# A change to a kernel

A Trainium2 kernel in raw Bass. Each change is traced through the code before it is run; then its result is given, and at the end why.

## The inputs

From the reference program:

~~~python
D_MODEL = 1024
BATCH = 1
SEQ = 1024
DEPTH = 1
DEC_BATCH = 8
DEC_SEQ = 1
PAST_LEN = 1024
PAGE_SIZE = 128
DA_HEADS = 4
DA_QK_DIM = 64
DA_V_DIM = 2 * DA_QK_DIM
FX_HEADS = 8
FX_DIM = 64
DA_Q_COLS = DA_HEADS * 2 * DA_QK_DIM
DA_K_COLS = DA_HEADS * 2 * DA_QK_DIM
DA_V_COLS = DA_HEADS * DA_V_DIM
FX_COLS = FX_HEADS * FX_DIM
D_IN = DA_Q_COLS + DA_K_COLS + DA_V_COLS + 3 * FX_COLS + FX_HEADS
MIX_WIDTH = DA_HEADS * DA_V_DIM + FX_HEADS * FX_DIM
D_FF = 2816
CONV_W = 3
ROPE_THETA = 10000.0
Q_BLOCK = 128
NORM_EPS = 1e-6
kernel_name = "hymba_diff_fox_convffn_step"
_drawn_inputs = setup_inputs
def setup_inputs(seed: int = 0) -> dict:
    key = jax.random.key(seed)
    ks = iter(jax.random.split(key, 40))
    f32 = jnp.float32
    nrm = lambda shape, s=1.0: jax.random.normal(next(ks), shape, f32) * s
    n_pages = PAST_LEN // PAGE_SIZE
    n_pool = (DEC_BATCH * n_pages * 5) // 4
    perm = jax.random.permutation(next(ks), n_pool)[:DEC_BATCH * n_pages]
    page_table = perm.reshape(DEC_BATCH, n_pages).astype(jnp.int32)
    return {
        "x_prompt": nrm((BATCH, SEQ, D_MODEL)),
        "x_sample": nrm((DEC_BATCH, DEC_SEQ, D_MODEL)),
        "cache_diff_k": nrm((DEPTH, n_pool, PAGE_SIZE, DA_HEADS, 2 * DA_QK_DIM)),
        "cache_diff_v": nrm((DEPTH, n_pool, PAGE_SIZE, DA_HEADS, DA_V_DIM)),
        "cache_fox_k": nrm((DEPTH, n_pool, PAGE_SIZE, FX_HEADS, FX_DIM)),
        "cache_fox_v": nrm((DEPTH, n_pool, PAGE_SIZE, FX_HEADS, FX_DIM)),
        "cache_fox_logf": jax.nn.log_sigmoid(3.0 + nrm((DEPTH, n_pool, PAGE_SIZE, FX_HEADS))),
        "state_ffn_conv": nrm((DEPTH, DEC_BATCH, CONV_W - 1, D_FF)),
        "page_table": page_table,
        "attn_pre_g": 1.0 + nrm((DEPTH, D_MODEL), 0.02),
        "w_in": nrm((DEPTH, D_MODEL, D_IN), D_MODEL ** -0.5),
        "b_f": 3.0 + nrm((DEPTH, FX_HEADS), 0.1),
        "lam_q1": nrm((DEPTH, DA_QK_DIM), 0.1),
        "lam_k1": nrm((DEPTH, DA_QK_DIM), 0.1),
        "lam_q2": nrm((DEPTH, DA_QK_DIM), 0.1),
        "lam_k2": nrm((DEPTH, DA_QK_DIM), 0.1),
        "subln_g": 1.0 + nrm((DEPTH, DA_V_DIM), 0.02),
        "w_o": nrm((DEPTH, MIX_WIDTH, D_MODEL), MIX_WIDTH ** -0.5),
        "attn_post_g": 1.0 + nrm((DEPTH, D_MODEL), 0.02),
        "ffn_pre_g": 1.0 + nrm((DEPTH, D_MODEL), 0.02),
        "w_gate": nrm((DEPTH, D_MODEL, D_FF), D_MODEL ** -0.5),
        "w_up": nrm((DEPTH, D_MODEL, D_FF), D_MODEL ** -0.5),
        "conv_w": nrm((DEPTH, CONV_W, D_FF), CONV_W ** -0.5),
        "conv_b": nrm((DEPTH, D_FF), 0.02),
        "w_down": nrm((DEPTH, D_FF, D_MODEL), D_FF ** -0.5),
        "ffn_post_g": 1.0 + nrm((DEPTH, D_MODEL), 0.02),
    }
def setup_inputs(seed=0):
    import zlib
    import numpy as np
    out = dict(_drawn_inputs(seed))
    spreads = {}
    factors = {'lam_q2': 8.0,
     'subln_g': 3.59,
     'attn_post_g': 3.51,
     'ffn_pre_g': 2.781,
     'conv_b': 5.025,
     'ffn_post_g': 16.997,
     'cache_fox_logf': 2.99}
    for name, (base, spread) in spreads.items():
        noise = np.random.default_rng([zlib.crc32(name.encode()), seed]).standard_normal(out[name].shape)
        drawn = base * np.exp(spread * noise) if base else spread * noise
        out[name] = __import__('jax').numpy.asarray(drawn.astype(out[name].dtype))
    for name, factor in factors.items():
        out[name] = (out[name] * factor).astype(out[name].dtype)
    return out
~~~

## The kernel

This version passes the check below. Parts that the changes do not touch are left out, as marked.

~~~python
import math
from contextlib import ExitStack
import numpy as np
import concourse.bass as bass
from concourse import mybir
F32 = mybir.dt.float32
F32R = mybir.dt.float32r
BF16 = mybir.dt.bfloat16
I32 = mybir.dt.int32
ALU = mybir.AluOpType
ACT = mybir.ActivationFunctionType
AX = mybir.AxisListType.X
P = 128
D = 1024
KC = D // P
SEQ = 1024
NT = SEQ // P
DB = 8
TOK = SEQ + DB
THIRD = TOK // 3
PAGES = 8
PAST = PAGES * P
NPOOL = DB * PAGES * 5 // 4
MAPS = 8
HD = 64
GRP = MAPS * HD
# ... lines 27 to 33 left out
LO_ROW = 32
# ... lines 35 to 41 left out
def shape_constants():
# ... lines 43 to 56 left out
    half = HD // 2
# ... lines 58 to 61 left out
        at = C_ROPE + t * P
# ... lines 63 to 65 left out
    for h in range(MAPS):
        c[h, C_SELH + h * P:C_SELH + (h + 1) * P] = 1.0
        c[LO_ROW + h, C_SELH + h * P:C_SELH + (h + 1) * P] = 1.0
    return c
class Place:
    def __init__(self, nc, base):
        self.nc, self.base, self.n, self.made = nc, base, 0, {}
    def at(self, off, name, cols, dt=F32):
        assert off + (2 if dt == BF16 else 4) * cols <= 212800, (name, off + 4 * cols)
        key = (off, name, cols, dt)
        if key not in self.made:
            self.made[key] = self._make(off, name, cols, dt)
        return self.made[key]
    def _make(self, off, name, cols, dt):
        self.n += 1
        return self.nc.alloc_sbuf_tensor_at(f"{name}_{self.n}", [P, cols], dt, offset=self.base + off)
def view(tensor, **dims):
    names = list(dims)
    return tensor[:, :].rearrange("p (%s) -> p %s" % (" ".join(names), " ".join(names)),
                             **{n: dims[n] for n in names[:-1]})
HT_BYTES = 4 * KC * TOK
R_HI, R_LO = 0, HT_BYTES
R_ID = 2 * HT_BYTES + 512
R_SMALL = R_ID + 512
R_F = R_SMALL + 256
R_PT = R_F + 864
R_OS = R_SMALL + 1408
# ... lines 93 to 98 stand in the diff
    ht_hi = view(place.at(R_HI, "ht_hi", KC * TOK, F32R), k=KC, t=TOK)
    ht_lo = view(place.at(R_LO, "ht_lo", KC * TOK, F32R), k=KC, t=TOK)
    ht_hi_f = ht_hi.bitcast(F32)
    ident = place.at(R_ID, "ident", P)
    o = R_FREE
    w_hi = view(place.at(o, "w_hi", 2 * KC * GRP, F32R), s=2, k=KC, n=GRP); o += 8 * KC * GRP
    w_lo = view(place.at(o, "w_lo", 2 * KC * GRP, F32R), s=2, k=KC, n=GRP); o += 8 * KC * GRP
    RAW = 3
    raw = view(place.at(o, "w_raw", RAW * 2 * GRP), s=RAW, k=2, n=GRP); o += 4 * RAW * 2 * GRP
# ... lines 108 to 111 left out
    hsp = view(place.at(o, "h_sample", KC * P, F32R), k=KC, m=P); o += 4 * KC * P
    assert o == R_ZS
# ... lines 114 to 116 left out
    x_sb = view(place.at(o, "x", 2 * D), s=2, n=D)
    xn = place.at(o + 8 * D, "xn", D)
    g_bc = place.at(o + 12 * D, "g_bc", D); o += 4 * KP * 2 * GRP
    assert o == R_SCORES
# ... lines 121 to 123 left out
    ssq, ms, rstd, expo, b_f = (small[:, 9 * n:9 * n + 9] for n in range(5))
    b_f = b_f[:, 0:MAPS]
    f_sb = place.at(R_F, "f_tmp", 3 * (NT + 1) * MAPS)
    junk = scores
# ... lines 128 to 130 left out
    sem = lambda n: io["ctx"].enter_context(nc.semaphore("a_" + n))
    consts_in, ssq_done, ms_done, rstd_done = map(sem, ["consts_in", "ssq_done", "ms_done", "rstd_done"])
    x_in = [sem("x_in0"), sem("x_in1")]
    xn_done, tr_done, hi_done, lo_done = map(sem, ["xn_done", "tr_done", "hi_done", "lo_done"])
    raw_in = [sem(f"raw_in{s}") for s in range(RAW)]
    w_hi_done, w_lo_done, proj_done, evac, rope_step = map(sem, ["w_hi_done", "w_lo_done", "proj_done", "evac", "rope_step"])
    z_done, z_copy = map(sem, ["z_done", "z_copy"])
    stored = [sem("stored0"), sem("stored1")]
    zs_stored, qs_stored = map(sem, ["zs_stored", "qs_stored"])
    qbc_in = [sem("qbc_in0"), sem("qbc_in1")]
    kp_in = [sem(f"kp_in{s}") for s in range(KP)]
    mult_done, red_done, zeroed = map(sem, ["mult_done", "red_done", "zeroed"])
    lf_in = sem("lf_in")
    lf = view(place.at(R_LF, "lf_pages", DB * PAGES * MAPS), g=DB * PAGES, h=MAPS)
    f_in, wf_done, f_done, f_step, f_stored = map(sem, ["f_in", "wf_done", "f_done", "f_step", "f_stored"])
    PS = io["PS"]
# ... lines 147 to 149 left out
    NS = NT + 1
# ... lines 151 to 160 left out
    per = (DB * PAGES + 3 * NS - 1) // (3 * NS)
    for n in range(DB * PAGES):
        pages_at.setdefault((PG0 + n // per // NS, n // per % NS), []).append(n)
    with nc.Block() as block:
        @block.sync
        def _(sp):
# ... lines 167 to 172 left out
            def load_x(t):
# ... lines 174 to 176 left out
                src = io["x"][t * P:t * P + P, :] if t < NT else io["xs"]
# ... lines 178 to 220 left out
        def _(pool):
# ... lines 222 to 241 left out
        def _(act):
# ... lines 243 to 248 left out
            def hi_part(t):
                n = P if t < NT else DB
                for half in range(2):
                    act.wait_ge(tr_done, 2 * t + half + 1)
                    src = PS[:, 4 + 2 * (t % 2) + half, 0:4 * n].rearrange("p (k n) -> p k n", n=n)
# ... lines 254 to 419 left out
        def _(pe):
# ... lines 421 to 441 left out
            for j, (i, t) in enumerate(steps):
# ... lines 443 to 448 left out
                parts = ([(ht_hi, w_hi), (ht_hi, w_lo), (ht_lo, w_hi)] if t < NT else [(hsp, w_hi), (hsp, w_lo)])
# ... lines 450 to 455 left out
def decode(nc, io, place):
# ... lines 457 to 481 left out
    cols = place.at(o, "cols", 16); o += 64
# ... lines 483 to 485 left out
    PS = io["PS"]
# ... lines 487 to 489 left out
    sem = lambda n: io["ctx"].enter_context(nc.semaphore("d_" + n))
    consts_in, zeroed, v_step, fb_done, mt_done, nm_done, e_done, lc_done = map(
        sem, ["consts_in", "zeroed", "v_step", "fb_done", "mt_done", "nm_done", "e_done", "lc_done"])
# ... lines 493 to 496 left out
    with nc.Block() as block:
        @block.sync
        def _(sp):
# ... lines 500 to 510 left out
        def _(pool):
            pool.memset(epad[:, :, :, :], 0.0).then_inc(zeroed, 1)
        @block.scalar
        def _(act):
# ... lines 515 to 525 left out
        def _(dve):
# ... lines 527 to 565 left out
            for k in range(2):
                nb = negm[:, :].rearrange("p (k b n m) -> p k b n m", k=2, b=DB, n=1)[:, k].to_broadcast([P, DB, PAGES, MAPS])
# ... lines 568 to 578 left out
            dve.wait_ge(zeroed, 1)
# ... lines 580 to 592 left out
        def _(pe):
            pe.wait_ge(consts_in, 80)
# ... lines 595 to 600 left out
            pe.matmul(FB.rearrange("p (b n m) -> p b n m", b=DB, m=MAPS), ones[0:DB, :],
                      lfpad[0:DB, :].rearrange("p (b n m) -> p b n m", b=DB, n=1).to_broadcast([DB, DB, PAGES, MAPS]),
# ... lines 603 to 612 left out
            for k, g in enumerate((VA, VF)):
# ... lines 614 to 618 left out
                    ins = pe.matmul(DOUT[k * HD:(k + 1) * HD, :], epad[:, k, g, :], vpage[:, g % VP, k * GRP:(k + 1) * GRP],
                                    start=False, stop=(g == DB * PAGES - 1), skip_group_check=True)
                ins.then_inc(v_used, 1)
            pe.wait_ge(v_step, io["D_GATED"])
# ... lines 623 to 628 stand in the diff
    neg_lam = small[:, 50:51]
    f_sb = place.at(R_F, "f_tmp", 3 * (NT + 1) * MAPS)
    o = 0
    ks = view(place.at(o, "k_split", 4 * SEQ, F32R), s=2, m=2, n=SEQ); o += 16 * SEQ
    qh = view(place.at(o, "q_hi", 4 * SEQ, F32R), s=2, m=2, n=SEQ); o += 16 * SEQ
    ql = view(place.at(o, "q_lo", 4 * SEQ, F32R), s=2, m=2, n=SEQ); o += 16 * SEQ
    vh = view(place.at(o, "v_hi", 2 * NT * P, F32R), s=2, t=NT, n=P); o += 8 * NT * P
    vl = view(place.at(o, "v_lo", 2 * NT * P, F32R), s=2, t=NT, n=P); o += 8 * NT * P
# ... lines 637 to 644 stand in the diff
    ath = view(place.at(o, "a_hi", 4 * SEQ, F32R), s=2, k=NT, q=2 * P); o += 16 * SEQ
    atl = view(place.at(o, "a_lo", 4 * SEQ, F32R), s=2, k=NT, q=2 * P); o += 16 * SEQ
    ot = view(place.at(R_OT, "o_transposed", 2 * P), q=2, n=P)
# ... lines 648 to 652 left out
    assert o <= 212800
# ... lines 654 to 656 left out
    PS = io["PS"]
    sem = lambda n: io["ctx"].enter_context(nc.semaphore("b_" + n))
    load_in = [sem("load_in0"), sem("load_in1")]
# ... lines 660 to 665 stand in the diff
    jobs = [(u, 2 * g + t, maps) for u in range(UNITS) for g in range(NT // 2)
            for maps in ([(0, 1)] if u < 4 else [(0,), (1,)]) for t in range(2)]
    NJ = len(jobs)
    first_job = [8 * u if u < 4 else 32 + 16 * (u - 4) for u in range(UNITS + 1)]
    maps_before = [0]
    for _, _, maps in jobs:
        maps_before.append(maps_before[-1] + len(maps))
    blocks_of = lambda t: [(c, min(4, t + 1 - c)) for c in range(0, t + 1, 4)]
    def prep_at(J):
        u = jobs[J][0]
        n = J - first_job[u]
        if u + 1 == UNITS or (u >= 4 and n % 2):
            return None
        return n if u < 4 else n // 2
    t_end, p_end, nb = [0] * NJ, [8] + [0] * (UNITS - 1), 8
    for J in range(NJ + 1):
        if J < NJ and prep_at(J) is not None:
            nb += 1
            p_end[jobs[J][0] + 1] = nb
        if J >= 1:
            nb += len(blocks_of(jobs[J - 1][1]))
            t_end[J - 1] = nb
# ... lines 688 to 693 left out
    with nc.Block() as block:
        @block.sync
        def _(sp):
            sp.dma_start(craw, io["consts"][:, C_ID:C_ID + 2 * P]).then_inc(consts_in, 16)
            sp.dma_start(selraw, io["consts"][:, C_SELH:C_SELH + MAPS * P]).then_inc(consts_in, 16)
            for u in range(UNITS):
                if u >= 2:
                    sp.wait_ge(t_done, p_end[u - 2])
                    sp.wait_ge(v_ready, u - 1)
                q, qc, k, v, kc = sources(u)
                for m in range(2):
                    for twice in range(2):
                        for dst, src, c in ((kd, k, kc), (qd, q, qc)):
# ... lines 707 to 712 stand in the diff
            pool.memset(ones, 1.0).then_inc(ones_done, 1)
            for G in range(NJ // 2):
                u, t, _ = jobs[2 * G]
                if G >= 2:
                    pool.wait_ge(pv_done, G - 1)
                for x in (ath, atl):
                    pool.memset(x[:, G % 2, t + 1, 0:P].bitcast(F32), 0.0).then_inc(zero_done, 1)
                n = 2 * G - first_job[u]
                if G and n != (4 if u < 4 else 6):
                    continue
                u = u + 1 if G else 0
                if u == UNITS:
                    continue
                pool.wait_ge(v_hi_done, u + 1)
                pool.tensor_tensor(vl[:, u % 2, :, :], vr[:, u % 2, :, :], vh[:, u % 2, :, :].bitcast(F32), ALU.subtract).then_inc(v_ready, 1)
# ... lines 728 to 731 left out
        def _(act):
            b = 0
            act.wait_ge(consts_in, 32)
            act.activation(cid[:, :], craw[:, 0:P], ACT.Copy).then_inc(consts_done, 1)
            act.activation(cmask[:, :], craw[:, P:2 * P], ACT.Copy).then_inc(consts_done, 1)
            act.activation(selh[:, :, :], selraw.rearrange("p (h n) -> p h n", n=P), ACT.Copy).then_inc(consts_done, 1)
            def prep_hi(n, u):
                nonlocal b
                act.wait_ge(t_done, b + 1)
                if n == 0 and u >= 2:
                    act.wait_ge(qk_done, maps_before[first_job[u - 1]])
                act.activation(hi_dst(n, u), PS[:, 4 + b % 3, :], ACT.Copy).then_inc(t_hi, 1)
                b += 1
            def v_hi(u):
# ... lines 746 to 748 left out
                act.activation(vh[:, u % 2, :, :], vr[:, u % 2, :, :], ACT.Copy).then_inc(v_hi_done, 1)
            def evac(G):
                w = P if jobs[2 * G][0] < 4 else HD
                act.wait_ge(pv_done, G + 1)
                if G:
                    act.wait_ge(ot_done, G)
                act.activation(ot[0:w, :, :].rearrange("p q n -> p (q n)"), PS[0:w, 7, 0:2 * P], ACT.Copy).then_inc(pv_copy, 1)
# ... lines 756 to 758 left out
            for J in range(NJ + 3):
                if J < NJ and prep_at(J) is not None:
                    prep_hi(prep_at(J), jobs[J][0] + 1)
                if 1 <= J <= NJ:
                    G, half = divmod(J - 1, 2)
                    for c, nblk in blocks_of(jobs[J - 1][1]):
                        act.wait_ge(t_done, b + 1)
                        if G >= 2:
                            act.wait_ge(pv_done, G - 1)
                        act.activation(ath[:, G % 2, c:c + nblk, half * P:(half + 1) * P],
                                       PS[:, 4 + b % 3, 0:nblk * P].rearrange("p (k q) -> p k q", q=P), ACT.Copy).then_inc(t_hi, 1)
                        b += 1
                if J < NJ:
                    u, t, maps = jobs[J]
                    for m in maps:
# ... lines 774 to 776 left out
                        if J >= 2:
                            act.wait_ge(t_done, t_end[J - 2])
                            if jobs[J - 2][0] < 4:
                                act.wait_ge(a_ready, J - 1)
                        k = m if u < 4 else 0
                        act.activation(probs[:, 2 * (J % 2) + k, 0:n], PS[:, 2 * (M % 2):2 * (M % 2) + 2, :].rearrange("p b c -> p (b c)")[:, 0:n],
                                       ACT.Exp, bias=stat[:, J % 8, k:k + 1], scale=SCALE,
                                       accum_out=stat[:, J % 8, 2 + k:3 + k]).then_inc(exp_done, 1)
                    if J - first_job[u] == 4 and u + 1 < UNITS:
                        v_hi(u + 1)
                if J >= 3 and J % 2:
                    evac((J - 3) // 2)
        @block.vector
        def _(dve):
            b = 0
            steps = [0, 0, 0]
# ... lines 793 to 799 left out
            step(0, cb_step, dve.tensor_tensor_scan(csum, ones, lft, 0.0, ALU.mult, ALU.add))
            step(0, cb_step, dve.tensor_scalar(csum, csum, -1.0 / SCALE, None, ALU.mult))
            step(0, cb_step, dve.tensor_copy(cb[0:MAPS, :], csum))
            step(0, cb_step, dve.tensor_tensor(cb[LO_ROW:LO_ROW + MAPS, :], csum, cb[0:MAPS, :].bitcast(F32), ALU.subtract))
            def prep_lo(n, u):
                nonlocal b
                kind, m, half = prep_batch(n)
                dve.wait_ge(t_hi, b + 1)
                src, cols = PS[:, 4 + b % 3, :], slice(half * 512, (half + 1) * 512)
                if kind == 0:
                    dst = ks[HD:, u % 2, m, cols]
                    dve.tensor_tensor(dst, src[HD:, :], dst.bitcast(F32), ALU.subtract).then_inc(t_lo, 1)
                else:
                    dve.tensor_tensor(ql[:, u % 2, m, cols], src, qh[:, u % 2, m, cols].bitcast(F32), ALU.subtract).then_inc(t_lo, 1)
# ... lines 814 to 816 left out
            def rows_out(G):
# ... lines 818 to 820 left out
                dve.wait_ge(ot_done, G + 1)
                for half in range(2):
                    dve.tensor_scalar(o_all[:, t + half, c:c + w], PS[:, 7, (2 + half) * P:(2 + half) * P + w],
                                      stat[:, (2 * G + half) % 8, 4:5], None, ALU.mult).then_inc(o_done, 1)
            for J in range(NJ + 4):
                if 1 <= J <= NJ and jobs[J - 1][0] < 4:
                    st = stat[:, (J - 1) % 8, :]
# ... lines 828 to 831 left out
                    if J >= 3:
                        dve.wait_ge(t_done, t_end[J - 3])
                    p0 = 2 * ((J - 1) % 2)
                    dve.scalar_tensor_tensor(asum[:, (J - 1) % 2, 0:n], probs[:, p0 + 1, 0:n], st[:, 6:7], probs[:, p0, 0:n],
                                             ALU.mult, ALU.add).then_inc(a_ready, 1)
                if J < NJ:
                    u, t, maps = jobs[J]
                    n = (t + 1) * P
                    for m in maps:
# ... lines 841 to 847 left out
                        dve.tensor_scalar(stat[:, J % 8, k:k + 1], stat[:, J % 8, 6 + k:7 + k], -SCALE, None, ALU.mult).then_inc(max_done, 1)
# ... lines 849 to 851 left out
                if 1 <= J <= NJ:
                    for c, nblk in blocks_of(jobs[J - 1][1]):
                        dve.wait_ge(t_hi, b + 1)
                        G, half = divmod(J - 1, 2)
                        sl = (slice(None), G % 2, slice(c, c + nblk), slice(half * P, (half + 1) * P))
# ... lines 857 to 865 left out
        def _(pe):
# ... lines 867 to 885 left out
            def qk(J):
# ... lines 887 to 890 left out
                for m in maps:
# ... lines 892 to 896 left out
                    rows = slice(t * P, (t + 1) * P)
# ... lines 898 to 909 left out
            def turn(J):
# ... lines 911 to 916 left out
                src = asum[:, J % 2, :] if u < 4 else probs[:, 2 * (J % 2), :]
                for c, nblk in blocks_of(t):
# ... lines 919 to 921 left out
                    ins.then_inc(t_done, 1)
                    b += 1
            def pv(G):
                u, t, maps = jobs[2 * G]
                pe.wait_ge(t_lo, t_end[2 * G + 1])
                pe.wait_ge(zero_done, 2 * G + 2)
                if 2 * G == first_job[u]:
                    pe.wait_ge(v_ready, u + 1)
                if G:
                    pe.wait_ge(o_done, 2 * G)
                w = P if u < 4 else HD
                c = 0 if u < 4 else maps[0] * HD
                for k in range(t + 2):
                    for n, (v, x) in enumerate(((vh, ath), (vh, atl), (vl, ath))):
                        ins = pe.matmul(PS[0:w, 7, 0:2 * P], v[:, u % 2, k, c:c + w], x[:, G % 2, k, :],
                                        start=(k == 0 and n == 0), stop=(k == t + 1 and n == 2))
                ins.then_inc(pv_done, 1)
            def turn_back(G):
                w = P if jobs[2 * G][0] < 4 else HD
                pe.wait_ge(pv_copy, G + 1)
# ... lines 942 to 946 left out
            for J in range(NJ + 4):
                if J < NJ:
# ... lines 949 to 952 left out
                if 1 <= J <= NJ:
# ... lines 954 to 956 left out
                if J >= 3 and J % 2 and J - 3 < NJ:
                    pv((J - 3) // 2)
def merge(nc, io, place):
    ident = place.at(R_ID, "ident", P)
# ... lines 961 to 977 stand in the diff
    st = view(place.at(o, "stat", 32 * 4), k=4, c=32); o += 512
    assert o <= 212800, o
# ... lines 980 to 1014 stand in the diff
                        sp.wait_ge(x2_done, t - 1)
                    src = io["x"][t * P:(t + 1) * P, :] if t < NT else io["xs"]
                    sp.dma_start(xr[0:rows(t), t % 2, :], src).then_inc(x_in[t % 2], 16)
# ... lines 1018 to 1151 stand in the diff
            def turn(t, src):
                nonlocal b
                n = rows(t)
                for half in range(2):
                    if b >= 4:
                        pe.wait_ge(t_lo, b - 3)
                    for k in range(4):
                        c = (4 * half + k) * P
                        ins = pe.transpose(PS[:, 4 + b % 4, k * n:k * n + n], src[:, c:c + P], ident[0:n, 0:n])
                    ins.then_inc(t_done, 1)
# ... lines 1162 to 1182 stand in the diff
                    turn(t - 1, h[0:rows(t - 1), :])
def ffn(nc, io, place):
    ident = place.at(R_ID, "ident", P)
    ht_hi = view(place.at(R_HI, "ht_hi", KC * TOK, F32R), k=KC, t=TOK)
    ht_lo = view(place.at(R_LO, "ht_lo", KC * TOK, F32R), k=KC, t=TOK)
    o = R_OS
    acc = view(place.at(o, "acc", KC * TOK), d=KC, t=TOK)
    rows_in = place.at(o, "rows_in", FF); o += 4 * KC * TOK
    a_hi = view(place.at(o, "act_hi", 4 * TOK, F32R), s=4, t=TOK); o += 16 * TOK
    a_lo = view(place.at(o, "act_lo", 4 * TOK, F32R), s=4, t=TOK); o += 16 * TOK
    WR = 3
    w_hi = view(place.at(o, "wgu_hi", WR * KC * P, F32R), s=WR, k=KC, n=P); o += 4 * WR * KC * P
    w_lo = view(place.at(o, "wgu_lo", WR * KC * P, F32R), s=WR, k=KC, n=P); o += 4 * WR * KC * P
    raw = view(place.at(o, "wgu_raw", 2 * KC * P), s=2, k=KC, n=P); o += 8 * KC * P
    wd_hi = view(place.at(o, "wd_hi", 2 * D, F32R), s=2, n=D); o += 8 * D
    wd_lo = view(place.at(o, "wd_lo", 2 * D, F32R), s=2, n=D); o += 8 * D
# ... lines 1199 to 1211 left out
    yb = view(place.at(e, "y_rows", 2 * D), s=2, n=D); e += 8 * D
    sq = place.at(e, "y_squares", D); e += 4 * D
    xr = view(place.at(e, "x2_rows", 2 * D), s=2, n=D); e += 8 * D
    out = view(place.at(e, "out_rows", 2 * D), s=2, n=D); e += 8 * D
    tail_rows = place.at(e, "tail_rows", FF); e += 4 * FF
    g_post = place.at(e, "ffn_post", D); e += 4 * D
    assert e <= R_ID
    PS = io["PS"]
    sem = lambda n: io["ctx"].enter_context(nc.semaphore("e_" + n))
    raw_in, wd_in, x2_in, stored = [[sem(f"{n}{s}") for s in range(2)] for n in ("raw_in", "wd_in", "x2_in", "stored")]
    rows_ready, cst_t, cst_done, zeroed, gu_hi, gu_lo, wdh, wdl = map(
        sem, ["rows_ready", "cst_t", "cst_done", "zeroed", "gu_hi", "gu_lo", "wdh", "wdl"])
    gate_done, up_done, g_evac, c_init, conv_step, conv_done, gelu_done, mul_done, a_hi_done, a_lo_done, tail_done = map(
        sem, ["gate_done", "up_done", "g_evac", "c_init", "conv_step", "conv_done", "gelu_done", "mul_done", "a_hi_done", "a_lo_done", "tail_done"])
    down_done, acc_done, g_in, state_stored, tt_done, tt_copy, tails_stored = map(
        sem, ["down_done", "acc_done", "g_in", "state_stored", "tt_done", "tt_copy", "tails_stored"])
    t_done, y_copy, y_sq, y_step, y_rstd, n_done, out_done = map(
        sem, ["t_done", "y_copy", "y_sq", "y_step", "y_rstd", "n_done", "out_done"])
    NG = FC // 2
    NS = NT + 1
    PER = 3 * KC
    rows = lambda t: P if t < NT else DB
# ... lines 1234 to 1238 left out
    with nc.Block() as block:
        @block.sync
        def _(sp):
# ... lines 1242 to 1282 left out
        def _(pool):
# ... lines 1284 to 1291 left out
            for f in range(FC + 2):
# ... lines 1293 to 1295 left out
                for q in down_halves(f):
                    pool.wait_ge(wdh, q + 1)
                    sl = (slice(None), q // 2 % 2, slice(q % 2 * 512, q % 2 * 512 + 512))
# ... lines 1299 to 1311 left out
        def _(act):
# ... lines 1313 to 1491 left out
def build(nc, io):
    with ExitStack() as ctx:
        io["ctx"] = ctx
        place = Place(nc, 16544)
        io["PS"] = ctx.enter_context(nc.psum_tensor("PS", [P, 8, 512], F32))
# ... lines 1497 to 1499 left out
        io["x2_dram"] = nc.dram_tensor("x2_dram", (TOK, D), F32).ap()
        io.update(D_PADS=6, D_M1=12, D_DIAG=15, D_SUB=18, D_PN=20, D_L=24, D_GATED=28)
# ... lines 1502 to 1508 left out
    arrays, io = {}, {}
# ... lines 1510 to 1512 left out
        io[name] = nc.dram_tensor(f"in_{name}", a.shape, mybir.dt.from_np(a.dtype), kind="ExternalInput").ap()
# ... lines 1514 to 1517 left out
        io[short] = io[name]
    for name, _ in _OUTS:
        io[name] = nc.dram_tensor(f"out_{name}", _FLAT[name], F32, kind="ExternalOutput").ap()
# ... lines 1521 to 1523 left out
~~~

## The check

Each version is built for the chip and then run in the instruction-level simulator with its race detector on. The run must end, and the outputs must be finite and agree with the reference within bounds. A version can fail by a data race, a semaphore race, a deadlock, NaN or inf, wrong values, a read of memory that it has not written, or a refusal by the build. The simulator fills memory that was never written with NaN and refuses most reads of bytes that still belong to an earlier tile. The race detector takes semaphore waits and drains, with what follows from them, as order. Queue order serves between TensorE's matmuls and transposes, except in the row-tile case below; on another engine it does not order a compute instruction's write after an earlier compute instruction's read, whatever the distance. It also counts as data races, when nothing orders them, two engines on one PSUM bank and 32-partition quadrant, reads included; two matmuls from different row tiles of one tiling mode into one bank and quadrant; and two Pool instructions in which different Q7 cores both read or both write the same 16 partitions, the cores being counted from each operand's start partition. A wait on an engine's compute instruction covers its earlier compute instructions. Most reads of SBUF or PSUM bytes last written under another tensor's name are refused, padding included.

## Change 1, to the kernel above

~~~diff
--- before.py
+++ after.py
@@ -93,6 +93,7 @@
 R_FREE = R_OS + 4 * D
 R_LF = R_OS + 1024
 R_OT = 4 * (12 * SEQ + 4 * SEQ)
+R_WO = R_FREE + 4 * NT * D
 R_ZS = R_FREE + 4 * (4 * KC * GRP + 6 * GRP + 6 * GRP + (NT + 1) * P + KC * P)
 R_SCORES = R_ZS + 4 * (6 * GRP + 8 * GRP)
 def project(nc, io, place):
@@ -623,6 +624,9 @@
             for k, dst in ((0, OD), (1, OF)):
                 ins = pe.matmul(dst[0:DB, :], selb[k * HD:(k + 1) * HD, :], gated[k * HD:(k + 1) * HD, :], start=True, stop=True)
             ins.then_inc(sel_done, 1)
+def output_weights(place):
+    parts = (("wo_raw", R_WO, F32), ("wo_hi", R_WO + 4 * KC * D, F32R), ("wo_lo", R_WO, F32R))
+    return [view(place.at(at, name, KC * D, dt), k=KC, n=D) for name, at, dt in parts]
 def attend(nc, io, place):
     ident = place.at(R_ID, "ident", P)
     small = place.at(R_SMALL, "small", 64)
@@ -637,8 +641,10 @@
     assert o <= R_ID
     o = R_FREE
     o_all = view(place.at(o, "o_all", NT * D), t=NT, n=D); o += 4 * NT * D
-    qd = view(place.at(o, "q_twice", 2 * 2 * NT * P), s=2, m=2, t=NT, n=P); o += 16 * NT * P
-    kd = view(place.at(o, "k_twice", 2 * 2 * NT * P), s=2, m=2, t=NT, n=P); o += 16 * NT * P
+    assert o == R_WO
+    twice = view(place.at(o, "qk_twice", 2 * 2 * 2 * NT * P), s=2, a=2, m=2, t=NT, n=P); o += 32 * NT * P
+    qd, kd = twice[:, :, 0], twice[:, :, 1]
+    wo_raw = output_weights(place)[0]
     vr = view(place.at(o, "v_raw", 2 * NT * P), s=2, t=NT, n=P); o += 8 * NT * P
     probs = view(place.at(o, "probs", 4 * SEQ), s=4, n=SEQ); o += 16 * SEQ
     asum = view(place.at(o, "a_sum", 2 * SEQ), s=2, n=SEQ); o += 8 * SEQ
@@ -660,6 +666,7 @@
     consts_in, consts_done, ones_done, lft_done, cb_step = map(sem, ["consts_in", "consts_done", "ones_done", "lft_done", "cb_step"])
     t_done, t_hi, t_lo, v_hi_done, v_ready = map(sem, ["t_done", "t_hi", "t_lo", "v_hi_done", "v_ready"])
     zero_done, pv_copy, ot_done = map(sem, ["zero_done", "pv_copy", "ot_done"])
+    wo_in = sem("wo_in")
     qk_done, max_step, max_done, exp_done, a_step, a_ready, pv_done, o_done = map(
         sem, ["qk_done", "max_step", "max_done", "exp_done", "a_step", "a_ready", "pv_done", "o_done"])
     UNITS = 8
@@ -707,6 +714,10 @@
                             sp.dma_start(dst[:, u % 2, m, :, twice * HD:(twice + 1) * HD],
                                          src[:, c + m * HD:c + (m + 1) * HD].rearrange("(t p) c -> p t c", p=P)).then_inc(load_in[u % 2], 16)
                 sp.dma_start(vr[:, u % 2, :, :], v[:, kc:kc + P].rearrange("(t p) c -> p t c", p=P)).then_inc(load_in[u % 2], 16)
+            for s in range(2):
+                sp.wait_ge(t_done, p_end[UNITS - 2 + s])
+                sp.dma_start(wo_raw[:, 4 * s:4 * s + 4, :], io["w_o"].rearrange("(k p) n -> p k n", p=P)[:, 4 * s:4 * s + 4, :]).then_inc(wo_in, 16)
+            sp.wait_ge(wo_in, 32)
         @block.gpsimd
         def _(pool):
             pool.memset(cb[:, :].bitcast(F32), 0.0).then_inc(ones_done, 1)
@@ -961,17 +972,14 @@
     ht_hi = view(place.at(R_HI, "ht_hi", KC * TOK, F32R), k=KC, t=TOK)
     ht_lo = view(place.at(R_LO, "ht_lo", KC * TOK, F32R), k=KC, t=TOK)
     osamp = place.at(R_OS, "o_sample", 2 * GRP)
+    w_raw, w_hi, w_lo = output_weights(place)
     o = R_FREE
     o_all = view(place.at(o, "o_all", NT * D), t=NT, n=D); o += 4 * NT * D
-    w_hi = view(place.at(o, "wo_hi", KC * D, F32R), k=KC, n=D); o += 4 * KC * D
-    w_lo = view(place.at(o, "wo_lo", KC * D, F32R), k=KC, n=D); o += 4 * KC * D
-    hsp = view(place.at(o, "o_sample_t", KC * P, F32R), k=KC, m=P)
-    raw = view(place.at(o, "wo_raw", 2 * 512), s=2, n=512); o += 4 * KC * P
-    sq = place.at(o, "squares", GRP); o += 4 * GRP
+    o += 8 * KC * D
     xr = view(place.at(o, "x_residual", 2 * D), s=2, n=D); o += 8 * D
-    yb = view(place.at(o, "y", 2 * D), s=2, n=D); o += 8 * D
-    x2 = place.at(o, "x2", D); o += 4 * D
+    x2 = view(place.at(o, "x2", 2 * D), s=2, n=D); o += 8 * D
     h = place.at(o, "h", D); o += 4 * D
+    junk = view(place.at(o, "squares", 2 * D), s=2, n=D); o += 8 * D
     g_post = place.at(o, "g_post", D); o += 4 * D
     g_pre = place.at(o, "g_pre", D); o += 4 * D
     g_sub = place.at(o, "g_sub", P); o += 4 * P
@@ -980,35 +988,31 @@
     PS = io["PS"]
     sem = lambda n: io["ctx"].enter_context(nc.semaphore("c_" + n))
     consts_in, consts_done, zeroed, w_hi_done, w_lo_done = map(sem, ["consts_in", "consts_done", "zeroed", "w_hi_done", "w_lo_done"])
-    raw_in, x_in = [[sem(f"{n}{s}") for s in range(2)] for n in ("raw_in", "x_in")]
-    a_step, a_sum, a_rstd, a_norm = map(sem, ["a_step", "a_sum", "a_rstd", "a_norm"])
-    pool_step, t_done, t_hi, t_lo, b_done = map(sem, ["pool_step", "t_done", "t_hi", "t_lo", "b_done"])
-    y_copy, y_low, y_ready, y_sq, y_rstd, c_step, x2_done, x2_stored, x2_sq, x2_rstd, h_done = map(
-        sem, ["y_copy", "y_low", "y_ready", "y_sq", "y_rstd", "c_step", "x2_done", "x2_stored", "x2_sq", "x2_rstd", "h_done"])
+    x_in = [sem("x_in0"), sem("x_in1")]
+    x2_stored = [sem("x2_stored0"), sem("x2_stored1")]
+    a_sq, a_rstd, a_norm, pool_step, t_done, t_hi, t_lo, b_done = map(
+        sem, ["a_sq", "a_rstd", "a_norm", "pool_step", "t_done", "t_hi", "t_lo", "b_done"])
+    y_sq, y_rstd, y_scaled, x2_done, x2_sq, x2_rstd, h_done = map(
+        sem, ["y_sq", "y_rstd", "y_scaled", "x2_done", "x2_sq", "x2_rstd", "h_done"])
     NS = NT + 1
     rows = lambda t: P if t < NT else DB
     attn = lambda t: o_all[:, t, :] if t < NT else osamp[0:DB, :]
-    a_batch = {0: 0}
-    h_batch, nb = {}, 2
-    for t in range(NS + 1):
+    y_of = lambda t: PS[0:rows(t), 2 * (t % 2):2 * (t % 2) + 2, :].rearrange("p b c -> p (b c)")
+    a_batch, h_batch, nb = {}, {}, 0
+    for t in range(-1, NS + 1):
         if t + 1 < NS:
             a_batch[t + 1] = nb
             nb += 2
         if t >= 1:
             h_batch[t - 1] = nb
             nb += 2
-    wo_v = io["w_o"].rearrange("(k p) n -> p k n", p=P)
-    NW = 2 * KC
+    A, Y, X = 0, 16, 20
     with nc.Block() as block:
         @block.sync
         def _(sp):
             sp.dma_start(g_sub[:, :], io["subln_g"].to_broadcast([P, P])).then_inc(consts_in, 16)
             sp.dma_start(g_post[:, :], io["attn_post_g"].to_broadcast([P, D])).then_inc(consts_in, 16)
             sp.dma_start(g_pre[:, :], io["ffn_pre_g"].to_broadcast([P, D])).then_inc(consts_in, 16)
-            for q in range(NW):
-                if q >= 2:
-                    sp.wait_ge(w_lo_done, q - 1)
-                sp.dma_start(raw[:, q % 2, :], wo_v[:, q // 2, q % 2 * 512:q % 2 * 512 + 512]).then_inc(raw_in[q % 2], 16)
             for t in range(NS + 1):
                 if t < NS:
                     if t >= 2:
@@ -1018,134 +1022,133 @@
                 if t >= 1:
                     u = t - 1
                     sp.wait_ge(x2_done, u + 1)
-                    sp.dma_start(io["x2_dram"][u * P:u * P + rows(u), :], x2[0:rows(u), :]).then_inc(x2_stored, 16)
-            sp.wait_ge(x2_stored, 16 * NS)
+                    sp.dma_start(io["x2_dram"][u * P:u * P + rows(u), :], x2[0:rows(u), u % 2, :]).then_inc(x2_stored[u % 2], 16)
+            for s in range(2):
+                sp.wait_ge(x2_stored[s], 16 * ((NS + 1 - s) // 2))
         @block.gpsimd
         def _(pool):
             n_step = 0
-            def rstd(k, t, c, width, done):
+            def rstd(t, cs, width, done):
                 nonlocal n_step
                 n = rows(t)
-                cs = slice(c, c + (4 if k == 0 else 1))
                 pool.tensor_scalar(st[0:n, 1, cs], st[0:n, 0, cs], 1.0 / width, EPS, ALU.mult, ALU.add).then_inc(pool_step, 1)
                 n_step += 1
                 pool.wait_ge(pool_step, n_step)
                 pool.tensor_tensor(st[0:n, 2, cs], st[0:n, 1, cs], st[0:n, 3, cs], ALU.pow).then_inc(done, 1)
             pool.memset(st[:, 3, :], -0.5).then_inc(zeroed, 1)
-            pool.wait_ge(w_lo_done, NW)
-            pool.memset(hsp.bitcast(F32), 0.0).then_inc(zeroed, 1)
-            pool.wait_ge(zeroed, 2)
-            for t in range(-1, NS + 1):
-                if t + 1 < NS:
-                    pool.wait_ge(a_sum, t + 2)
-                    rstd(0, t + 1, 4 * ((t + 1) % 2), P, a_rstd)
-                if 1 <= t:
-                    pool.wait_ge(y_sq, t)
-                    rstd(1, t - 1, 8 + (t - 1) % 2, D, y_rstd)
-                    pool.wait_ge(x2_sq, t)
-                    rstd(1, t - 1, 10 + (t - 1) % 2, D, x2_rstd)
+            pool.wait_ge(zeroed, 1)
+            def a_stat(v):
+                pool.wait_ge(a_sq, 4 * v + 4)
+                rstd(v, slice(A + 4 * (v % 4), A + 4 * (v % 4) + 4), P, a_rstd)
+            for v in range(3):
+                a_stat(v)
+            for u in range(NS):
+                pool.wait_ge(y_sq, u + 1)
+                rstd(u, slice(Y + u % 2, Y + u % 2 + 1), D, y_rstd)
+                if u + 3 < NS:
+                    a_stat(u + 3)
+                pool.wait_ge(x2_sq, u + 1)
+                rstd(u, slice(X + u % 2, X + u % 2 + 1), D, x2_rstd)
         @block.scalar
         def _(act):
             b = 0
-            def hi(t, dst_of):
+            def hi(t):
                 nonlocal b
                 n = rows(t)
                 for half in range(2):
                     act.wait_ge(t_done, b + 1)
                     src = PS[:, 4 + b % 4, 0:4 * n].rearrange("p (k n) -> p k n", n=n)
-                    act.activation(dst_of(half), src, ACT.Copy).then_inc(t_hi, 1)
+                    act.activation(ht_hi[:, 4 * half:4 * half + 4, t * P:t * P + n], src, ACT.Copy).then_inc(t_hi, 1)
                     b += 1
-            for q in range(NW):
-                act.wait_ge(raw_in[q % 2], 16 * (q // 2 + 1))
-                act.activation(w_hi[:, q // 2, q % 2 * 512:q % 2 * 512 + 512], raw[:, q % 2, :], ACT.Copy).then_inc(w_hi_done, 1)
-            for t in range(-1, NS + 1):
+            def a_squares(v):
+                n = rows(v)
+                for k in range(4):
+                    c = A + 4 * (v % 4) + k
+                    if v >= 4 and k == 0:
+                        act.wait_ge(a_norm, 4 * (v - 3))
+                    if v or k:
+                        act.wait_ge(a_sq, 4 * v + k)
+                    act.activation(junk[0:n, 1, 0:P], attn(v)[:, k * P:(k + 1) * P], ACT.Square, accum_out=st[0:n, 0, c:c + 1]).then_inc(a_sq, 1)
+            for v in range(2):
+                a_squares(v)
+            for k in range(KC):
+                act.activation(w_hi[:, k, :], w_raw[:, k, :], ACT.Copy).then_inc(w_hi_done, 1)
+                if k == 1:
+                    hi(0)
+            a_squares(2)
+            for t in range(NS + 1):
                 u = t - 1
                 if u >= 0:
                     n = rows(u)
                     act.wait_ge(b_done, u + 1)
+                    if u:
+                        act.wait_ge(x2_sq, u)
                     if u >= 2:
-                        act.wait_ge(x2_done, u - 1)
-                    psum = PS[:, 2 * (u % 2):2 * (u % 2) + 2, :]
-                    act.activation(yb[0:n, u % 2, :].rearrange("p (b c) -> p b c", b=2), psum[0:n], ACT.Copy).then_inc(y_copy, 1)
-                    if u == NT:
-                        act.activation(yb[0:n, 1 - u % 2, :].rearrange("p (b c) -> p b c", b=2), psum[LO_ROW:LO_ROW + DB], ACT.Copy).then_inc(y_low, 1)
-                        act.wait_ge(y_ready, 1)
-                    act.wait_ge(y_copy, u + 1)
-                    if u:
-                        act.wait_ge(x2_stored, 16 * u)
-                        act.wait_ge(h_done, u)
-                        act.wait_ge(x2_sq, u)
-                    act.activation(x2[0:n, :], yb[0:n, u % 2, :], ACT.Square, accum_out=st[0:n, 0, 8 + u % 2:9 + u % 2]).then_inc(y_sq, 1)
+                        act.wait_ge(y_scaled, u - 1)
+                    act.activation(junk[0:n, 0, :], y_of(u), ACT.Square, accum_out=st[0:n, 0, Y + u % 2:Y + u % 2 + 1]).then_inc(y_sq, 1)
                 if t + 1 < NS:
-                    v = t + 1
-                    if v == NT:
-                        act.wait_ge(zeroed, 2)
-                    hi(v, (lambda half: ht_hi[:, 4 * half:4 * half + 4, v * P:(v + 1) * P]) if v < NT else
-                       (lambda half: hsp[:, 4 * half:4 * half + 4, 0:DB]))
+                    hi(t + 1)
                 if u >= 0:
+                    if u + 3 < NS:
+                        a_squares(u + 3)
                     act.wait_ge(x2_done, u + 1)
-                    if u:
-                        act.wait_ge(t_done, h_batch[u - 1] + 2)
-                    act.activation(h[0:n, :], x2[0:n, :], ACT.Square, accum_out=st[0:n, 0, 10 + u % 2:11 + u % 2]).then_inc(x2_sq, 1)
-                    hi(u, lambda half: ht_hi[:, 4 * half:4 * half + 4, u * P:u * P + n])
+                    act.wait_ge(y_sq, u + 1)
+                    if u >= 2:
+                        act.wait_ge(h_done, u - 1)
+                    act.activation(junk[0:n, 0, :], x2[0:n, u % 2, :], ACT.Square, accum_out=st[0:n, 0, X + u % 2:X + u % 2 + 1]).then_inc(x2_sq, 1)
+                    hi(u)
         @block.vector
         def _(dve):
             b = 0
-            n_a, n_c = 0, 0
-            def lo(t, hi_of, dst_of):
+            def lo(t):
                 nonlocal b
                 n = rows(t)
                 for half in range(2):
                     dve.wait_ge(t_hi, b + 1)
                     src = PS[:, 4 + b % 4, 0:4 * n].rearrange("p (k n) -> p k n", n=n)
-                    dve.tensor_tensor(dst_of(half), src, hi_of(half).bitcast(F32), ALU.subtract).then_inc(t_lo, 1)
+                    sl = (slice(None), slice(4 * half, 4 * half + 4), slice(t * P, t * P + n))
+                    dve.tensor_tensor(ht_lo[sl], src, ht_hi[sl].bitcast(F32), ALU.subtract).then_inc(t_lo, 1)
                     b += 1
+            def norm_attn(v):
+                n = rows(v)
+                dve.wait_ge(a_rstd, v + 1)
+                for k in range(4):
+                    c = A + 4 * (v % 4) + k
+                    head = attn(v)[:, k * P:(k + 1) * P]
+                    dve.scalar_tensor_tensor(head, head, st[0:n, 2, c:c + 1], g_sub[0:n, :], ALU.mult, ALU.mult).then_inc(a_norm, 1)
             dve.wait_ge(consts_in, 48)
             dve.tensor_scalar(g_sub[:, :], g_sub[:, :], 1.0 - LAM_INIT, None, ALU.mult).then_inc(consts_done, 1)
-            for q in range(NW):
-                dve.wait_ge(w_hi_done, q + 1)
-                sl = (slice(None), q // 2, slice(q % 2 * 512, q % 2 * 512 + 512))
-                dve.tensor_tensor(w_lo[sl], raw[:, q % 2, :], w_hi[sl].bitcast(F32), ALU.subtract).then_inc(w_lo_done, 1)
             dve.wait_ge(consts_done, 1)
-            for t in range(-1, NS + 1):
-                u, v = t - 1, t + 1
-                if v < NS:
-                    n = rows(v)
-                    src = attn(v)[:, 0:GRP]
-                    c = 4 * (v % 2)
-                    dve.tensor_tensor(sq[0:n, :], src, src, ALU.mult).then_inc(a_step, 1)
-                    n_a += 1
-                    dve.wait_ge(a_step, n_a)
-                    dve.tensor_reduce(st[0:n, 0, c:c + 4], sq[0:n, :].rearrange("p (h c) -> p h c", h=4), AX, ALU.add).then_inc(a_sum, 1)
+            norm_attn(0)
+            for k in range(KC):
+                dve.wait_ge(w_hi_done, k + 1)
+                dve.tensor_tensor(w_lo[:, k, :], w_raw[:, k, :], w_hi[:, k, :].bitcast(F32), ALU.subtract).then_inc(w_lo_done, 1)
+                if k == 1:
+                    lo(0)
+            norm_attn(1)
+            for t in range(NS + 1):
+                u = t - 1
+                if t + 2 < NS:
+                    norm_attn(t + 2)
+                if t + 1 < NS:
+                    lo(t + 1)
                 if u >= 0:
                     m = rows(u)
-                    if u == NT:
-                        dve.wait_ge(y_copy, NS)
-                        dve.wait_ge(y_low, 1)
-                        dve.tensor_tensor(yb[0:m, u % 2, :], yb[0:m, u % 2, :], yb[0:m, 1 - u % 2, :], ALU.add).then_inc(y_ready, 1)
+                    row = x2[0:m, u % 2, :]
                     dve.wait_ge(y_rstd, u + 1)
-                    dve.scalar_tensor_tensor(x2[0:m, :], yb[0:m, u % 2, :], st[0:m, 2, 8 + u % 2:9 + u % 2], g_post[0:m, :], ALU.mult, ALU.mult).then_inc(c_step, 1)
-                    n_c += 1
-                    dve.wait_ge(c_step, n_c)
+                    if u >= 2:
+                        dve.wait_ge(x2_stored[u % 2], 16 * (u // 2))
+                        dve.wait_ge(h_done, u - 1)
+                    dve.scalar_tensor_tensor(row, y_of(u), st[0:m, 2, Y + u % 2:Y + u % 2 + 1], g_post[0:m, :], ALU.mult, ALU.mult).then_inc(y_scaled, 1)
+                    dve.wait_ge(y_scaled, u + 1)
                     dve.wait_ge(x_in[u % 2], 16 * (u // 2 + 1))
-                    dve.tensor_tensor(x2[0:m, :], x2[0:m, :], xr[0:m, u % 2, :], ALU.add).then_inc(x2_done, 1)
-                if v < NS:
-                    dve.wait_ge(a_rstd, v + 1)
-                    s3 = src.rearrange("p (h c) -> p h c", h=4)
-                    dve.tensor_tensor(s3, s3, st[0:n, 2, c:c + 4].rearrange("p (h c) -> p h c", c=1).to_broadcast([n, 4, P]), ALU.mult).then_inc(a_step, 1)
-                    n_a += 1
-                    dve.wait_ge(a_step, n_a)
-                    dve.tensor_tensor(s3, s3, g_sub[0:n, :].rearrange("p (h c) -> p h c", h=1).to_broadcast([n, 4, P]), ALU.mult).then_inc(a_norm, 1)
-                    if v < NT:
-                        cols = slice(v * P, (v + 1) * P)
-                        lo(v, lambda half: ht_hi[:, 4 * half:4 * half + 4, cols], lambda half: ht_lo[:, 4 * half:4 * half + 4, cols])
-                    else:
-                        lo(v, lambda half: hsp[:, 4 * half:4 * half + 4, 0:DB], lambda half: hsp[:, 4 * half:4 * half + 4, LO_ROW:LO_ROW + DB])
-                if u >= 0:
+                    dve.tensor_tensor(row, row, xr[0:m, u % 2, :], ALU.add).then_inc(x2_done, 1)
+                    dve.wait_ge(x2_done, u + 1)
                     dve.wait_ge(x2_rstd, u + 1)
-                    dve.scalar_tensor_tensor(h[0:m, :], x2[0:m, :], st[0:m, 2, 10 + u % 2:11 + u % 2], g_pre[0:m, :], ALU.mult, ALU.mult).then_inc(h_done, 1)
-                    cu = slice(u * P, u * P + m)
-                    lo(u, lambda half: ht_hi[:, 4 * half:4 * half + 4, cu], lambda half: ht_lo[:, 4 * half:4 * half + 4, cu])
+                    if u:
+                        dve.wait_ge(t_done, h_batch[u - 1] + 2)
+                    dve.scalar_tensor_tensor(h[0:m, :], row, st[0:m, 2, X + u % 2:X + u % 2 + 1], g_pre[0:m, :], ALU.mult, ALU.mult).then_inc(h_done, 1)
+                    lo(u)
         @block.tensor
         def _(pe):
             b = 0
@@ -1162,21 +1165,20 @@
                     b += 1
             for t in range(-1, NS + 1):
                 if t + 1 < NS:
-                    pe.wait_ge(a_norm, t + 2)
+                    pe.wait_ge(a_norm, 4 * (t + 2))
                     turn(t + 1, attn(t + 1))
                 if 0 <= t < NS:
-                    if t == 0:
-                        pe.wait_ge(w_lo_done, NW)
                     pe.wait_ge(t_lo, a_batch[t] + 2)
                     if t >= 2:
-                        pe.wait_ge(y_copy, t - 1)
-                    parts = ([(ht_hi, w_hi), (ht_hi, w_lo), (ht_lo, w_hi)] if t < NT else [(hsp, w_hi), (hsp, w_lo)])
+                        pe.wait_ge(y_scaled, t - 1)
                     for half in range(2):
                         for k in range(KC):
-                            for n, (a, w) in enumerate(parts):
-                                at = a[:, k, t * P:(t + 1) * P] if t < NT else a[:, k, :]
-                                ins = pe.matmul(PS[:, 2 * (t % 2) + half, :], at, w[:, k, half * 512:half * 512 + 512],
-                                                start=(n == 0 and k == 0), stop=(n == len(parts) - 1 and k == KC - 1))
+                            if t == 0 and half == 0:
+                                pe.wait_ge(w_lo_done, k + 1)
+                            for n, (a, w) in enumerate(((ht_hi, w_hi), (ht_hi, w_lo), (ht_lo, w_hi))):
+                                ins = pe.matmul(PS[0:rows(t), 2 * (t % 2) + half, :], a[:, k, t * P:t * P + rows(t)],
+                                                w[:, k, half * 512:half * 512 + 512],
+                                                start=(n == 0 and k == 0), stop=(n == 2 and k == KC - 1))
                     ins.then_inc(b_done, 1)
                 if t >= 1:
                     pe.wait_ge(h_done, t)
~~~

### Trace

1. Hunks in the diff's order.
   - `R_WO` and `output_weights` name three tensors: `wo_raw` and `wo_lo` at `R_WO`, and `wo_hi` at `R_WO + 4*KC*D`.
   - In attend, `q_twice` and `k_twice` become one `qk_twice`. New `wo_in` covers two DMAs into `wo_raw`.
   - Merge gets a new layout: `hsp`, `yb`, `sq` and the raw ring go; `x2` is doubled; `junk` is new.
   - Merge semaphores change: `a_sq`, `y_scaled`, `x2_stored[2]`. The `st` columns are split by `A, Y, X = 0, 16, 20`.
   - The loops on SP, Pool, Act, DVE and PE are rewritten. The y rows are read directly from PSUM banks 0-3.

2. Bytes. HT_BYTES = 33024, R_ID = 66560, R_SMALL = 67072, R_OS = 68480, R_FREE = 72576, R_WO = 105344. `qk_twice` holds 8192 fp32, which is 32768 bytes, matching `o += 32 * NT * P`. `wo_raw` has the same extent, and `wo_hi` runs 138112 to 170880. In merge, xr ends at 179072, x2 at 187264, h at 191360, junk at 199552, g_post at 203648, g_pre at 207744, g_sub at 208256 and st at 208768. The limit is 212800, so it fits with 4032 bytes left.

3. Can the `wo_raw` DMA overwrite live q/k data? The outermost index of `twice` is s, 16384 bytes each. `wo_raw[:, 4*s:4*s+4]` covers those same 16384 bytes. Slot 0 last serves unit 6 and slot 1 unit 7. SP waits `t_done >= p_end[6]`, then `p_end[7]`, the counts through the preparation transposes of those units. The printed later consumers use `ks`, `qh`, `ql` and PSUM. The PE loop that transposes `qd`/`kd` is left out. The existing reload guard `sp.wait_ge(t_done, p_end[u - 2])` expresses the same dependency, and its other wait, `v_ready`, concerns `vr`, which is not overwritten here. The loop variable `twice` in the sync function is local, and `qd`, `kd` are bound before it.

4. Is `wo_raw` complete, and under its own name, when merge reads it? `sp.wait_ge(wo_in, 32)` is the total of both DMAs, so partial increments cannot meet it. `place.at` caches by (off, name, cols, dt), so merge gets the same tensor object. `o_all` crosses the same block boundary. The call order in `build` is left out.

5. The alias of `w_lo` on `w_raw`. Act reads `w_raw[:, k]` and increments `w_hi_done`. DVE waits `k + 1`, then subtracts with output on exactly the bytes of its first input. Two-input operations have no 2-port mode, as the Trainium skill's VectorE page states, and the overlap is exact, element on element. Act's read of k=3 touches only row 3, which DVE has not rewritten. No row of `w_raw` is read after its `w_lo` is written. PE waits `w_lo_done, k + 1` in the first half-pass, through k=7, so the second half and later t are covered.

6. Attention statistics. Each Act square writes `junk[0:n, 1, 0:P]`; `act.wait_ge(a_sq, 4 * v + k)` orders the repeated writes. For v=4, column slot 0 returns: the wait is `a_norm >= 4`, meaning norm 0 finished, which implies Pool read and wrote that slot earlier. For v=8 the wait is 20, norm 4. Pool waits `4v + 4`. DVE norms heads in place after `a_rstd`, so after Act's reads. PE waits `4*(t+2)`: 4 for tile 0, 36 for tile 8.

7. The y path. At u=2 Act overwrites st column 16 after `y_scaled >= 1`, that is, after DVE used u=0. `junk` slot 0 alternates: y(u) waits `x2_sq >= u`, and X(u) waits `y_sq >= u+1`. Column 20 at u=2 waits `h_done >= 1`. Pool's rewrite of st rows 1 and 2 follows these through `y_sq` and `x2_sq`.

8. PSUM banks. Act reads banks 0,1 for u=0; DVE reads them after `y_rstd`, so not together. PE at t=2 waits `y_scaled >= 1` before reusing them. Meanwhile t=1 uses banks 2,3. Transposes use 4 + b%4, with `t_lo >= b-3` before reuse, and DVE reads a bank only after Act's `t_hi`. The `scalar_tensor_tensor` has one PSUM tensor input, which is legal.

9. Batch order. PE gives a0, a1, a2, h0, a3, h1 and so on. Act: hi(0) inside the weight loop, hi(1) at t=0, hi(2) then hi(h0) at t=1. DVE follows the same sequence. `a_batch[0]=0`, `a_batch[1]=2`, `a_batch[2]=4`, `h_batch[0]=6`. All agree.

10. Deadlock question at t=1. DVE norm 3 stands before scaled 0, and needs Pool `a_stat(3)`, which follows y_sq 1 and needs Act's squares 3. Those stand after hi(2), which needs turn(2), needing norm 2 at DVE's t=0. Act waits for `x2_done` only afterwards. No cycle. At t=2, turn(3) follows h0, which needs h_done 1, given by DVE at t=1. Squares 4 need norm 0 only. At the end norm 8 comes at t=6, with `a_stat(8)` at u=5 on Pool and squares 8 on Act at u=5. Turn(8) comes at t=7 and h8 at t=9. At the start hi(0) waits only on norm 0, which DVE issues before its weight loop.

11. x2 and h. At u=2 DVE waits `x2_stored[0] >= 16` (store 0) and `h_done >= 1`; Act's square of u=0 precedes h(0) through `x2_rstd`. The in-place add waits `y_scaled`. h(u) waits `t_done >= h_batch[u-1]+2`, so the single h buffer is free. The xr reload at t waits `x2_done >= t-1`. Final waits: 16*5 for slot 0 and 16*4 for slot 1, adding to nine stores.

12. Could h's transposes overwrite `ht_hi` columns that a matmul still needs? Act passed `b_done >= u+1` at the top of the trip, so matmul u has finished. DVE's `ht_lo` write follows `t_hi`.

13. Tile 8. `rows` is 8; columns 1024:1032 fit TOK = 1032. The transpose writes 4*8 columns per bank; the matmul has M=8 with output `PS[0:8]` and a start flag for each half. All three products are included, so the removed low-row addition is not needed. Stale rows are never read.

14. Leftovers. `y_copy`, `y_low`, `a_step`, `a_sum` and `raw_in` have no printed waits left in merge. Merge's semaphores fall from 29 to 24, plus one in attend.

15. Weighing: no access is found unordered and no wait unreachable. The riskiest new access is the weight DMA over `qk_twice`, closed by `sp.wait_ge(t_done, p_end[UNITS - 2 + s])`; the in-place `w_lo` is closed by `dve.wait_ge(w_hi_done, k + 1)`. The remaining doubt lies in left-out lines. The forecast is a pass.

Verdict before the run: it passes the check (chance of passing: 87 in 100).

### Result

The version passed the check.

## Why change 1 passed

A near version failed with a data race:

~~~text
RaceCondition: Single-core race (core 0)
WRITE(wo_raw_43_5533) without proper synchronization with prior op WRITE(qk_twice_42_5532) that updates b_load_in1 to 464, but this WRITE only waited on b_load_in1 >= 432. Both are SDMA packets (numbered per (queue, engine) ring, over the whole run, in the order their producers registered them): prior is packets on HWDGE queue of SP (qSPDynamicHW) engines 0,1,2,3,4,5,6,7,8,9,10,11,12,13,14,15 (#376 on engine 0); current is packets on HWDGE queue of SP (qSPDynamicHW) engines 0,1,2,3,4,5,6,7,8,9,10,11,12,13,14,15 (#388 on engine 0): same ring (engine 0), but no packet from #376 up to (not includ [cut]
[cut]
~~~

From that version to this one (the hunks that bear on the fault; 10 others are left out):

~~~diff
--- before.py
+++ after.py
@@ -717,7 +715,8 @@
                                          src[:, c + m * HD:c + (m + 1) * HD].rearrange("(t p) c -> p t c", p=P)).then_inc(load_in[u % 2], 16)
                 sp.dma_start(vr[:, u % 2, :, :], v[:, kc:kc + P].rearrange("(t p) c -> p t c", p=P)).then_inc(load_in[u % 2], 16)
-            sp.wait_ge(t_done, p_end[UNITS - 2])
-            for k in range(KC):
-                sp.dma_start(wo_raw[:, k, :], io["w_o"][k * P:(k + 1) * P, :]).then_inc(wo_in[k], 16)
+            for s in range(2):
+                sp.wait_ge(t_done, p_end[UNITS - 2 + s])
+                sp.dma_start(wo_raw[:, 4 * s:4 * s + 4, :], io["w_o"].rearrange("(k p) n -> p k n", p=P)[:, 4 * s:4 * s + 4, :]).then_inc(wo_in, 16)
+            sp.wait_ge(wo_in, 32)
         @block.gpsimd
         def _(pool):
~~~

The easiest place to break is `wo_raw` lying on the bytes of `qk_twice`. `R_WO` starts both. Each slot of `twice` is 16384 bytes, so weight rows 0 to 3 cover slot 0 (last unit 6) and rows 4 to 7 cover slot 1 (last unit 7).

This version splits the load in two. Each half waits `sp.wait_ge(t_done, p_end[UNITS - 2 + s])`, so rows 4 to 7 start only after unit 7's preparation transposes, which need unit 7's loads landed (the transposing lines are left out).

The near version waited once, on `p_end[UNITS - 2]`, then loaded all eight rows. A unit puts nine DMAs, 144, on its `load_in`, so `b_load_in1 >= 432` covers units 1, 3 and 5. The value 464 is unit 7's second load, the first `qd` one. Row 4 likely is the write named, since it covers `qd`, m=0, of slot 1.

The rule is in the message and on the DMA page: DMAs on one ring are not ordered in their writes; only a completion, waited for directly or through what follows from it, orders them. On a chip the near version could therefore leave q data in the weights (not run). `sp.wait_ge(wo_in, 32)` then holds the block until both halves have landed.

The trace in hindsight. The forecast was right. Step 3 decided it: it matched rows `4*s:4*s+4` to slot s and tied them to `p_end[6]` and `p_end[7]`, the wait that the near version lacked for unit 7. It framed the risk as live data being read; the message shows the sharper form, a load still writing. Step 3 rested on the left-out transposes of `qd` and `kd`, and step 4 on the call order in `build`; the pass settles both for the checker. The recounted byte total of 208768, leaving 4032, and the semaphore counts of 29 and 24 stand.

To carry over. When a DMA prefetch is laid over a double-buffered load area, match each piece of the new tensor to the slot it covers, and check that its wait reaches the last unit loaded into that slot; issue order on the same queue does not order the two writes.
